# A change to a kernel

A Trainium2 kernel in Tile for eight cores. Each change is traced through the code before it is run; then its result is given, and at the end why.

## The inputs

From the reference program:

~~~python
D_MODEL = 1024
BATCH = 1
SEQ = 256
DEPTH = 1
MIX_WIDTH = D_MODEL
HGRN_WIDTH = MIX_WIDTH // 2
HGRN_HEADS = 4
HGRN_HEAD_DIM = HGRN_WIDTH // HGRN_HEADS
HGRN_CHUNK = 64
POOL_WIDTH = MIX_WIDTH - HGRN_WIDTH
POOL_WINDOWS = (2, 4, 8, 16)
POOL_GROUP = POOL_WIDTH // len(POOL_WINDOWS)
IN_PROJ_WIDTH = 4 * HGRN_WIDTH + POOL_WIDTH
N_MEM = 256
XATTN_HEADS = 4
XATTN_HEAD_DIM = D_MODEL // XATTN_HEADS
N_EXPERTS = 32
TOP_K = 4
D_EXPERT = D_MODEL
SWIGLU_LIMIT = 7.0
SWIGLU_ALPHA = 1.702
MOE_BLOCK = 256
DEEPNORM_ALPHA = (2.0 * DEPTH) ** 0.25
DEEPNORM_BETA = (8.0 * DEPTH) ** -0.25
LN_EPS = 1e-5
RMS_EPS = 1e-6
kernel_name = "hgrn2_pool_memxattn_moe_deepnorm"
_drawn_inputs = setup_float32
def setup_float32(seed: int = 0) -> dict:
    key = jax.random.key(0)
    ks = jax.random.split(key, 24)
    f32 = jnp.float32
    nrm = lambda k, shape, s: jax.random.normal(k, shape, f32) * s
    L, D, E, F = DEPTH, D_MODEL, N_EXPERTS, D_EXPERT
    return {
        "x": nrm(ks[0], (BATCH, SEQ, D), 1.0),
        "mem": nrm(ks[1], (BATCH, N_MEM, D), 1.0),
        "w_in": nrm(ks[2], (L, D, IN_PROJ_WIDTH), D ** -0.5),
        "lb_logits": nrm(ks[3], (L + 1, HGRN_WIDTH), 1.0),
        "hgrn_norm_w": 1.0 + nrm(ks[4], (L, HGRN_WIDTH), 0.02),
        "w_pool": nrm(ks[5], (L, len(POOL_WINDOWS), POOL_GROUP, POOL_GROUP), POOL_GROUP ** -0.5),
        "pool_scale": 1.0 + nrm(ks[6], (L, POOL_WIDTH), 0.1),
        "w_out": nrm(ks[7], (L, MIX_WIDTH, D), MIX_WIDTH ** -0.5 * DEEPNORM_BETA),
        "ln1_w": 1.0 + nrm(ks[8], (L, D), 0.02),
        "ln1_b": nrm(ks[9], (L, D), 0.02),
        "w_xq": nrm(ks[10], (L, D, D), D ** -0.5),
        "w_xk": nrm(ks[11], (L, D, D), D ** -0.5),
        "w_xv": nrm(ks[12], (L, D, D), D ** -0.5 * DEEPNORM_BETA),
        "w_xo": nrm(ks[13], (L, D, D), D ** -0.5 * DEEPNORM_BETA),
        "ln2_w": 1.0 + nrm(ks[14], (L, D), 0.02),
        "ln2_b": nrm(ks[15], (L, D), 0.02),
        "w_router": nrm(ks[16], (L, D, E), D ** -0.5),
        "b_router": nrm(ks[17], (L, E), 0.01),
        "w1": nrm(ks[18], (L, E, D, 2 * F), D ** -0.5),
        "b1": nrm(ks[19], (L, E, 2 * F), 0.02),
        "w2": nrm(ks[20], (L, E, F, D), F ** -0.5 * DEEPNORM_BETA),
        "b2": nrm(ks[21], (L, E, D), 0.02),
        "ln3_w": 1.0 + nrm(ks[22], (L, D), 0.02),
        "ln3_b": nrm(ks[23], (L, D), 0.02),
    }
def setup_float32(seed=0):
    import zlib
    import numpy as np
    out = dict(_drawn_inputs(seed))
    spreads = {}
    factors = {'hgrn_norm_w': 3.66,
     'b_router': 3.906,
     'b1': 8.0,
     'b2': 6.47,
     'ln3_w': 2.827,
     'ln3_b': 2.91}
    for name, (base, spread) in spreads.items():
        noise = np.random.default_rng([zlib.crc32(name.encode()), seed]).standard_normal(out[name].shape)
        drawn = base * np.exp(spread * noise) if base else spread * noise
        out[name] = __import__('jax').numpy.asarray(drawn.astype(out[name].dtype))
    for name, factor in factors.items():
        out[name] = (out[name] * factor).astype(out[name].dtype)
    return out
def setup_inputs():
    return {k: jnp.asarray(v).astype(jnp.bfloat16) for k, v in setup_float32(0).items()}
~~~

## The kernel

This version passes the check below. Parts that the changes do not touch are left out, as marked.

~~~python
import numpy as np
import concourse.bass as bass
from concourse import mybir
BF = mybir.dt.bfloat16
F32 = mybir.dt.float32
A = mybir.AluOpType
AF = mybir.ActivationFunctionType
X = mybir.AxisListType.X
G8 = [list(range(8))]
ALPHA = 2.0 ** 0.25
CAP = 64
def input_shard_spec():
    C = ("core_a", "core_b", "hbm")
    H = ("core_b", "hbm")
    return {
        "w1": (None, C, None, None),
        "w2": (None, C, None, None),
        "b1": (None, C, None),
        "lb_logits": (None, H),
        "hgrn_norm_w": (None, H),
        "w_pool": (None, H, None, None),
        "pool_scale": (None, H),
# ... lines 23 to 28 left out
def _tables():
# ... lines 30 to 36 left out
    PM = np.stack([pools[r % 4] for r in range(8)]).astype(np.float32)
# ... lines 38 to 41 left out
def kernel(tc, ins, outs):
# ... lines 43 to 54 left out
    P = es.enter_context(tc.sbuf_pool(name="P", bufs=1))
    MP = es.enter_context(tc.sbuf_pool(name="MP", bufs=1))
    esp, es1 = ExitStack(), ExitStack()
    PS = esp.enter_context(tc.psum_pool(name="PS", bufs=1))
    def ps(shape, dt=F32, name="ps"):
        return PS.tile(shape, dt, tag="ps", bufs=6, name=name)
    def pb(shape, dt=F32, name="pb"):
        return PS.tile(shape, dt, tag="bg", bufs=2, name=name)
    KB = 1024
# ... lines 64 to 68 left out
    def at(reg, shape, dt, name):
        n = 1
        for d in shape[1:]:
            n *= d
        n *= 4 if dt == F32 else 2
        n = (n + 31) // 32 * 32
        cur = cursor[reg]
        off = cur[0]
        cur[0] += n
        assert cur[0] <= cur[1], (reg, name, cur)
        return MP.tile(shape, dt, offset=off, name=name)
    mm = nc.tensor.matmul
    V, S, GP = nc.vector, nc.scalar, nc.gpsimd
    def after(b, a):
        tc.add_manual_dep(b.ins, a.ins.name, mybir.DependencyInfo(mybir.DependencyClass.NoSync, mybir.DependencyReason.DATA), reason="order")
    rcv = at("dst", [128, 8, 8, 32], BF, "rcv")
    x1a = at("dst", [128, 8, 8, 16, 2], BF, "x1a")
    rs1 = P.tile([128, 2], F32, name="rs1")
    xar = P.tile([128, 8, 4, 32], BF, name="xar")
    x2t = P.tile([128, 2, 1024], BF, name="x2t")
    gal = P.tile([128, 2, 34], F32, name="gal")
# ... lines 90 to 92 left out
    wi = ins["w_in"][0].rearrange("(c p) n -> p c n", p=128)
    def load(dst, src):
        nc.sync.dma_start(out=dst, in_=src)
    def load_win(j, off):
        load(win[:, :, j * 128:(j + 1) * 128], wi[:, :, bass.ds(off, 128)])
    lbr = at("pre", [128, 2, 128], BF, "lbr")
    prs = P.tile([3, 128], BF, name="prs")
    prm_r = P.tile([112, 128], BF, name="prm_r")
# ... lines 101 to 103 left out
    flg = P.tile([128, 2], F32, name="flg")
# ... lines 105 to 111 left out
    brr = P.tile([16, 32], BF, name="brr")
# ... lines 113 to 136 left out
    cst = P.tile([128, 384], BF, name="cst")
    idn = cst[:, 0:128]
    Ut = cst[:, 128:256]
    ones_b = cst[:, 256:384]
    NW, NM = 9 * 128, 8 * 128
    tab = at("pre", [128, NW + NM], BF, "tab")
    Wt = tab[:, 0:NW]
    Mt = tab[:, NW:NW + NM]
    zero = GP.to_reg(0.0)
    def keep(dst, src, pattern, op, base, cm):
        GP.affine_select(dst, src, pattern, op, zero, base=base, channel_multiplier=cm)
    GP.memset(ones_b, 1.0)
    keep(idn, ones_b, [[-1, 128]], A.is_equal, 0, 1)
    warm = P.tile([128, 128], BF, name="warm")
    GP.memset(warm[:], 0.0)
    GP.memset(Mt, 0.0)
    keep(Wt[:, 896:1024], ones_b, [[-1, 128]], A.is_gt, 0, 1)
    keep(Wt[:, 1024:1152], ones_b, [[1, 128]], A.is_ge, 0, -1)
# ... lines 155 to 173 left out
    def stream(dst, src):
        d = nc.sync.dma_start(out=dst, in_=src)
        if len(hist) >= depth[0]:
            tc.add_manual_dep(
                d.ins, hist[-depth[0]].ins.name,
                mybir.DependencyInfo(mybir.DependencyClass.Sync, mybir.DependencyReason.DATA),
                reason="stream depth",
            )
        hist.append(d)
    w1t, w2t, last = {}, {}, {}
    def load_w1(e, off):
        w1t[e] = MP.tile([128, 8, 2048], BF, name=f"w1_{e}", offset=off * KB)
        src = ins["w1"][0, e].rearrange("(c p) f -> p c f", p=128)
        for j in range(8):
            for k in (0, 4):
                stream(w1t[e][:, k:k + 4, j * 256:(j + 1) * 256], src[:, k:k + 4, j * 256:(j + 1) * 256])
    def load_w2(e, off):
        w2t[e] = MP.tile([128, 8, 1024], BF, name=f"w2_{e}", offset=off * KB)
        src = ins["w2"][0, e].rearrange("(c p) f -> p c f", p=128)
        for j in range(4):
            for k in (0, 4):
                stream(w2t[e][:, k:k + 4, j * 256:(j + 1) * 256], src[:, k:k + 4, j * 256:(j + 1) * 256])
    load_w1(0, 0)
    load_w2(0, 32)
    pw = ps([128, 128], F32, "pw")
    for i in range(20):
        mm(pw[:], warm[:, 0:128], warm[:, 0:128], start=True, stop=True)
    def transpose_tok(src, dst, alloc):
        for th in range(2):
            for q in range(2):
                pt = alloc([128, 4, 128], BF, "pt")
                for c in range(4):
                    nc.tensor.transpose(pt[:, c, :], src[:, th, (q * 4 + c) * 128:(q * 4 + c + 1) * 128], idn)
                eng = V.tensor_copy if (th + q) % 2 == 0 else S.copy
                eng(dst[:, q * 4:q * 4 + 4, th * 128:(th + 1) * 128], pt[:])
    xT = at("hg", [128, 8, 256], BF, "xT")
    transpose_tok(xtok, xT, ps)
    pp = ps([128, 4], BF, "pp")
    nc.tensor.transpose(pp[:, 0:3], prs[:], idn[0:3, 0:3])
    psc3 = P.tile([128, 3], F32, name="psc3")
    V.tensor_copy(psc3[:], pp[:, 0:3])
    omlc = P.tile([128, 2], F32, name="omlc")
    V.tensor_tensor(omlc[:, 1:2], psc3[:, 1:2], psc3[:, 0:1], A.subtract)
    S.activation(omlc[:, 0:1], omlc[:, 1:2], AF.Sigmoid)
    lbd = at("pre", [128, 3, 128], F32, "lbd")
    V.tensor_tensor(lbd[:, 0, :], lbr[:, 0, :], lbr[:, 1, :], A.subtract)
    S.activation(lbd[:, 1, :], lbd[:, 0, :], AF.Sigmoid)
    S.activation(lbd[:, 2, :], lbd[:, 0, :], AF.Sigmoid, scale=-1.0)
    lb_r, oml_r = lbd[:, 1, :], lbd[:, 2, :]
    pf = ps([128, 2, 128], F32, "pf")
# ... lines 224 to 231 left out
    kT = at("hs", [128, 256], BF, "kT")
    ksig = S.activation(kT[:], pfT[:], AF.Sigmoid, scale=-1.0)
    pl1 = S.preload_act_table_set("natural_log_exp_and_others")
    after(pl1, ksig)
    V.tensor_tensor(lf[:], lf[:], oml_r.unsqueeze(1).broadcast_to([128, 2, 128]), A.mult)
    V.tensor_tensor(lf[:], lf[:], lb_r.unsqueeze(1).broadcast_to([128, 2, 128]), A.add)
    S.activation(lf[:], lf[:], AF.Ln)
    lfh = at("hs", [128, 2, 128], BF, "lfh")
    lfl = at("hs", [128, 2, 128], BF, "lfl")
    V.tensor_copy(lfh[:], lf[:])
    V.tensor_tensor(lfl[:], lf[:], lfh[:], A.subtract)
    pq = ps([128, 256], F32, "pq")
    for c in range(8):
# ... lines 245 to 252 left out
    vt = at("hs", [128, 2, 128], BF, "vt")
    S.copy(vt[:], pvg[:, :, 0, :])
    gw = at("hs", [128, 2, 128], F32, "gw")
    ge = at("hs", [128, 2, 128], F32, "ge")
    V.tensor_scalar(ge[:], pvg[:, :, 1, :], -80.0, None, A.max)
    S.activation(ge[:], ge[:], AF.Exp, scale=-1.0)
    S.activation(ge[:], ge[:], AF.Ln, bias=1.0)
    S.activation(ge[:], ge[:], AF.Exp, scale=-1.0)
    V.tensor_tensor(gw[:], ge[:], pvg[:, :, 1, :], A.mult)
    GP.tensor_tensor(gw[:], gw[:], nwr[:].unsqueeze(1).broadcast_to([128, 2, 128]), A.mult)
    Eb = at("hg", [128, 2, 8, 128], BF, "Eb")
    Qb = at("hg", [128, 2, 8, 128], BF, "Qb")
    Kb = at("hg", [128, 2, 8, 128], BF, "Kb")
    for th in range(2):
        for q in range(2):
# ... lines 268 to 271 left out
            elif th == 0:
                rng = [(512, 1024, 0)]
            else:
                rng = [(512, 896, 0), (1024, 1152, 384)]
            for (a, b, o0) in rng:
                mm(fl[:, o0:o0 + b - a], lfh[:, th, :], Wt[:, a:b], start=True, stop=False)
                mm(fl[:, o0:o0 + b - a], lfl[:, th, :], Wt[:, a:b], start=False, stop=True)
            S.activation(Eb[:, th, q * 4:q * 4 + 4, :], pe_[:], AF.Exp)
            sl = slice(q * 4, q * 4 + 4)
            V.tensor_tensor(Qb[:, th, sl, :], Eb[:, th, sl, :], qT[:, th * 128:(th + 1) * 128].unsqueeze(1).broadcast_to([128, 4, 128]), A.mult)
            (V if q == 0 else GP).tensor_tensor(Kb[:, th, sl, :], Eb[:, th, sl, :], kT[:, th * 128:(th + 1) * 128].unsqueeze(1).broadcast_to([128, 4, 128]), A.mult)
    Pm = at("hg", [128, 2, 8, 128], BF, "Pm")
    P7 = at("hs", [128, 128], BF, "P7")
    Mv = Mt.rearrange("p (l t) -> p l t", l=8)
    for th in range(2):
        for q in range(2):
            pp_ = ps([128, 4, 128], F32, "pp_")
            for i in range(4):
                l = q * 4 + i
                if l < 7:
                    mm(pp_[:, i, :], Kb[:, th, l, :], Qb[:, th, l, :], start=True, stop=True)
                else:
                    mm(pp_[:, i, :], kT[:, th * 128:(th + 1) * 128], qT[:, th * 128:(th + 1) * 128], start=True, stop=True)
            V.tensor_tensor(Pm[:, th, q * 4:q * 4 + 4, :], pp_[:], Mv[:, q * 4:q * 4 + 4, :], A.mult)
    p7 = ps([128, 128], F32, "p7")
    mm(p7[:], Kb[:, 0, 7, :], Qb[:, 1, 7, :], start=True, stop=True)
    S.copy(P7[:], p7[:])
    po = ps([128, 2, 128], F32, "po")
    for th in range(2):
        for l in range(8):
            mm(po[:, th, :], Pm[:, th, l, :], vt[:, th, :], start=(l == 0), stop=(l == 7 and th == 0))
        if th == 1:
            mm(po[:, 1, :], P7[:], vt[:, 0, :], start=False, stop=True)
    ssq = at("hs", [128, 4], F32, "ssq")
    junk = at("hs", [128, 128], F32, "junk")
    for th in range(2):
        S.activation(junk[:], po[:, th, :], AF.Square, accum_out=ssq[:, th:th + 1])
    V.tensor_scalar(ssq[:, 0:2], ssq[:, 0:2], 1.0 / 128, 1e-6, A.mult, A.add)
    S.activation(ssq[:, 2:4], ssq[:, 0:2], AF.Ln)
    S.activation(ssq[:, 2:4], ssq[:, 2:4], AF.Exp, scale=-0.5)
    hr = at("hs", [128, 2, 128], BF, "hr")
    for th in range(2):
        V.scalar_tensor_tensor(hr[:, th, :], po[:, th, :], ssq[:, 2 + th:3 + th], gw[:, th, :], A.mult, A.mult)
    psf = P.tile([128, 1], F32, name="psf")
    V.tensor_tensor(psf[:], psc3[:, 2:3], flg[:, 1:2], A.mult)
    ppl = ps([128, 256], F32, "ppl")
    for th in range(2):
        mm(ppl[:], vt[:, th, :], pmt[:, th, :], start=(th == 0), stop=(th == 1))
    pol = at("hs", [128, 256], BF, "pol")
    S.copy(pol[:], ppl[:])
    ppo = ps([128, 256], F32, "ppo")
    mm(ppo[:], wpl[:], pol[:], start=True, stop=True)
    hpl = at("hs", [128, 256], F32, "hpl")
    V.tensor_scalar(hpl[:], ppo[:], psf[:, 0:1], None, A.mult)
    pht = ps([128, 2, 128], BF, "pht")
    for th in range(2):
        nc.tensor.transpose(pht[:, th, :], hr[:, th, :], idn)
    blk = at("hs", [128, 256], BF, "blk")
    V.scalar_tensor_tensor(blk[:], pht[:].rearrange("p a b -> p (a b)"), flg[:, 0:1], hpl[:], A.mult, A.add)
    xown = P.tile([128, 8, 32], BF, name="xown")
    V.tensor_copy(xown[:], xT[:, :, bass.ds(pidv * 32, 32)])
    prt = at("hg", [128, 8, 256], BF, "prt")
    for q in range(4):
        pm_ = ps([128, 2, 256], F32, "pm_")
        for i in range(2):
            c = q * 2 + i
            mm(pm_[:, i, :], wout[:, c * 128:(c + 1) * 128], blk[:], start=True, stop=True)
        (V.tensor_copy if q % 2 == 0 else S.copy)(prt[:, 2 * q:2 * q + 2, :], pm_[:])
    x1a_in = x1a[:].rearrange("p c r q h -> p c r (q h)")
    cc1 = es1.enter_context(tc.collective(replica_groups=G8, shared_outs=[rcv[:], x1a_in, rs1[:], xar[:], x2t[:], gal[:]], sems=6))
    sem1 = list(cc1.sems)
    def send(cc, sem, dst, src, **kw):
        inc = cc.remote_dma_broadcast_einops(dst, src, remote_sem=sem, **kw)
        return lambda: cc.wait_inc(sem, inc, acquire=[dst])
    send(cc1, sem1[0], rcv[:], prt[:], rearrange="R p c (S t) -> S p R c t")()
    pr1 = ps([128, 8, 32], F32, "pr1")
    for r in range(8):
        last["pr1"] = mm(pr1[:].rearrange("p c t -> p (c t)"), idn, rcv[:, r].rearrange("p c t -> p (c t)"), start=(r == 0), stop=(r == 7))
    epsc = P.tile([128, 1], F32, name="epsc")
    GP.memset(epsc[:], 1e-5)
    onesf = P.tile([128, 128], F32, name="onesf")
    GP.memset(onesf[:], 1.0 / 1024)
    def bt(ap):
        return ap.unsqueeze(1).broadcast_to([128, 8, 32])
    def bc(ap):
        return ap.unsqueeze(2).broadcast_to([128, 8, 32])
    def row_stats(r, tag):
        sq = P.tile([128, 8, 32], F32, tag="ln_sq", name="ln_sq")
        S.activation(sq[:], r[:], AF.Square)
        st = P.tile([128, 2, 32], F32, tag="ln_st", name="ln_st")
        V.reduce_sum(st[:, 0, :], r[:].rearrange("p c t -> p t c"), X)
        V.reduce_sum(st[:, 1, :], sq[:].rearrange("p c t -> p t c"), X)
        pt_ = ps([16, 2, 2], F32, "pt_")
        for hh in range(2):
            for k in range(2):
                mm(pt_[:, k, hh:hh + 1], st[:, k].rearrange("p (q h) -> p h q", h=2)[:, hh, :], onesf[:, 0:1], start=True, stop=True)
        ms = P.tile([16, 2, 2], F32, name=f"ms_{tag}")
        t_ = P.tile([16, 4, 2], F32, name=f"mt_{tag}")
        V.tensor_copy(ms[:], pt_[:])
        V.tensor_tensor(t_[:, 0, :], ms[:, 0, :], ms[:, 0, :], A.mult)
        V.scalar_tensor_tensor(t_[:, 1, :], ms[:, 1, :], 1e-5, t_[:, 0, :], A.add, A.subtract)
        S.activation(t_[:, 2, :], t_[:, 1, :], AF.Ln)
        S.activation(ms[:, 1, :], t_[:, 2, :], AF.Exp, scale=-0.5)
        return st, ms
    def norm_bg(r, st, i, outp):
        pT = ps([128, 2, 32], F32, "pT")
        mm(pT[:].rearrange("p a t -> p (a t)"), onesf[:], st[:].rearrange("p a t -> p (a t)"), start=True, stop=True)
        mv = P.tile([128, 4, 32], F32, tag="ln_mv", name="ln_mv")
        V.tensor_copy(mv[:, 0:2, :], pT[:])
        GP.tensor_tensor(mv[:, 2, :], mv[:, 0, :], mv[:, 0, :], A.mult)
        GP.tensor_tensor(mv[:, 3, :], mv[:, 1, :], mv[:, 2, :], A.subtract)
        GP.tensor_scalar(mv[:, 3, :], mv[:, 3, :], 1e-5, None, A.add)
        S.activation(mv[:, 1, :], mv[:, 3, :], AF.Ln)
        S.activation(mv[:, 1, :], mv[:, 1, :], AF.Exp, scale=-0.5)
        GP.tensor_tensor(outp, r[:], bt(mv[:, 0, :]), A.subtract)
        GP.tensor_tensor(outp, outp, bt(mv[:, 1, :]), A.mult)
        GP.tensor_tensor(outp, outp, bc(lnp(2 * i)), A.mult)
        GP.tensor_tensor(outp, outp, bc(lnp(2 * i + 1)), A.add)
    r1 = P.tile([128, 8, 32], F32, name="r1")
    r1b = at("as", [128, 8, 32], BF, "r1b")
    V.scalar_tensor_tensor(r1b[:], xown[:], ALPHA, pr1[:], A.mult, A.add)
    V.scalar_tensor_tensor(r1[:], xown[:], ALPHA, pr1[:], A.mult, A.add)
    wait_x1 = send(cc1, sem1[1], x1a_in, r1b[:], repeat="R p c t -> S p c R t")
    st1, ms1 = row_stats(r1, "1")
# ... lines 396 to 399 left out
    pp2 = pb([128, 112], BF, "pp2")
    nc.tensor.transpose(pp2[:], prm_r[:], idn[0:112, 0:112])
    prm = P.tile([128, 112], F32, name="prm")
    V.tensor_copy(prm[:], pp2[:])
    b1c = prm[:, 0:64].rearrange("p (e c) -> p e c", e=4)
    def lnp(i):
        return prm[:, 64 + 8 * i:72 + 8 * i]
    mT = at("mt", [128, 8, 256], BF, "mT")
    transpose_tok(mtok, mT, pb)
    kh = at("as", [128, 2, 256], BF, "kh")
    vh = at("as", [128, 2, 256], BF, "vh")
    def head_cols(w_, d_):
        p_ = pb([128, 2, 256], F32, "pkv")
        for dc in range(2):
            for c in range(8):
                m_ = mm(p_[:, dc, :], w_[:, c, dc * 128:(dc + 1) * 128], mT[:, c, :], start=(c == 0), stop=(c == 7))
                if dc == 0 and c == 0:
                    first = m_
        S.copy(d_[:], p_[:])
        return first
    head_cols(wk, kh)
    wqT = at("wt", [128, 2, 8, 128], BF, "wqT")
    for dc in range(2):
        for q in range(2):
            pt = pb([128, 4, 128], BF, "ptq")
            for c in range(4):
                nc.tensor.transpose(pt[:, c, :], wq[:, q * 4 + c, dc * 128:(dc + 1) * 128], idn)
            S.copy(wqT[:, dc, q * 4:q * 4 + 4, :], pt[:])
    bwc = P.tile([128, 8, 2], BF, name="bwc")
    V.tensor_copy(bwc[:, :, 0], lnp(1))
# ... lines 430 to 434 left out
    qbc = P.tile([128, 2, 2, 128], BF, name="qbc")
# ... lines 436 to 442 left out
    bA = at("a0", [128, 2, 256], F32, "bA")
    S.copy(bA[:, 0, :], pba[:, 0, :])
    S.mul(bA[:, 1, :], pba[:, 1, :], 1.0 / 1024)
    Am = at("wt", [128, 8, 256], BF, "Am")
    for q in range(4):
        p_ = pb([128, 2, 256], F32, "pA")
        for i in range(2):
            c = q * 2 + i
            for dc in range(2):
                a_ = mm(p_[:, i, :], wqT[:, dc, c, :], kh[:, dc, :], start=(dc == 0), stop=(dc == 1))
                if c == 0 and dc == 0:
                    after(a_, last["pr1"])
            V.scalar_tensor_tensor(Am[:, c, :], p_[:, i, :], prm[:, 64 + c:65 + c], bA[:, 1, :], A.mult, A.subtract)
    norm_bg(r1, st1, 0, x1[:])
# ... lines 457 to 463 left out
        p_ = pb([128, 512], F32, "pB")
# ... lines 465 to 471 left out
    b16c = P.tile([128, 8, 16], F32, name="b16c")
# ... lines 473 to 476 left out
    rbias = P.tile([16, 32], F32, name="rbias")
# ... lines 478 to 481 left out
    wmn = P.tile([128, 32], F32, name="wmn")
# ... lines 483 to 504 left out
        p_ = ps([128, 2, 256], F32, "pxa")
# ... lines 506 to 515 left out
    r2 = P.tile([128, 8, 32], F32, name="r2")
    r2b = P.tile([128, 8, 32], BF, name="r2b")
# ... lines 518 to 537 left out
    gts = P.tile([16, 2, 34], F32, name="gts")
# ... lines 539 to 542 left out
    for hh in range(2):
        S.activation(ex[:, hh, :], lg[:, hh, :], AF.Exp, bias=rs[:, hh:hh + 1])
        V.scalar_tensor_tensor(gts[:, hh, 0:32], lg[:, hh, :], m8[:, hh, 3:4], ex[:, hh, :], A.is_ge, A.mult, accum_out=rs[:, 2 + hh:3 + hh])
    V.reciprocal(rs[:, 4:6], rs[:, 2:4])
# ... lines 547 to 553 left out
    x2 = P.tile([128, 8, 32], F32, name="x2")
    norm_bg(r2, st2, 1, x2[:])
    x2h = P.tile([128, 8, 32], BF, name="x2h")
    x2l = P.tile([128, 8, 32], BF, name="x2l")
    GP.tensor_scalar(x2h[:], x2[:], ALPHA, None, A.mult)
    V.scalar_tensor_tensor(x2l[:], x2[:], ALPHA, x2h[:], A.mult, A.subtract)
    pw2 = ps([128, 512], F32, "pw2")
    for i in range(26):
        f_ = mm(pw2[:, 0:384], idn, cst[:], start=True, stop=True)
        if i == 0:
            after(f_, t_)
    m4 = P.tile([128, 2, 4], BF, name="m4")
    g4 = P.tile([128, 2, 4], F32, name="g4")
    V.tensor_copy(g4[:], gal[:, :, bass.ds(pidv * 4, 4)])
    V.tensor_scalar(m4[:], g4[:], 0.0, None, A.is_gt)
    ppos = ps([128, 2, 4], F32, "ppos")
    mm(ppos[:, 0, :], Ut, m4[:, 0, :], start=True, stop=True)
    mm(ppos[:, 1, :], Ut, m4[:, 1, :], start=True, stop=False)
    mm(ppos[:, 1, :], ones_b, m4[:, 0, :], start=False, stop=True)
    pos = P.tile([128, 2, 4], F32, name="pos")
    V.tensor_scalar(pos[:], m4[:], -4096.0, 4096.0, A.mult, A.add)
    V.tensor_tensor(pos[:], pos[:], ppos[:], A.add)
    pcnt = ps([128, 4], F32, "pcnt")
    for hh in range(2):
        mm(pcnt[:], ones_b, m4[:, hh, :], start=(hh == 0), stop=(hh == 1))
    iot = P.tile([128, CAP], F32, name="iot")
    GP.iota(iot[:], [[1, CAP]], base=0, channel_multiplier=0, allow_small_or_imprecise_dtypes=True)
    Sel = at("sel", [128, 8, CAP], BF, "Sel")
    V.tensor_tensor(Sel[:], iot[:].unsqueeze(1).broadcast_to([128, 8, CAP]), pos[:].rearrange("p h e -> p (h e)").unsqueeze(2).broadcast_to([128, 8, CAP]), A.is_equal)
    Sv = Sel[:].rearrange("p (h e) s -> p h (e s)", h=2)
    for hh in range(2):
        V.tensor_scalar(x2t[:, hh, :], x2t[:, hh, :], gal[:, hh, 32:33], gal[:, hh, 33:34], A.subtract, A.mult)
    xg = P.tile([128, 8, 4 * CAP], BF, name="xg")
    for c in range(8):
        p_ = ps([128, 256], F32, "pxg")
        for hh in range(2):
            mm(p_[:], x2t[:, hh, c * 128:(c + 1) * 128], Sv[:, hh, :], start=(hh == 0), stop=(hh == 1))
        if c % 2 == 0:
            V.tensor_scalar(xg[:, c, :], p_[:], prm[:, 80 + c:81 + c], prm[:, 88 + c:89 + c], A.mult, A.add)
        else:
            S.activation(xg[:, c, :], p_[:], AF.Identity, scale=prm[:, 80 + c:81 + c], bias=prm[:, 88 + c:89 + c])
    ovf = P.tile([128, 1], F32, name="ovf")
    ovi = P.tile([128, 1], mybir.dt.int32, name="ovi")
    V.reduce_max(ovf[:], pcnt[:], X)
    V.tensor_scalar(ovi[:], ovf[:], float(CAP), None, A.is_gt)
    g16 = P.tile([16, 2, 32], BF, name="g16")
    GP.tensor_copy(g16[:], gts[:, :, 0:32])
    Gw = at("sel", [128, 8, CAP], BF, "Gw")
    GP.tensor_tensor(Gw[:], Sel[:], g4[:].rearrange("p h e -> p (h e)").unsqueeze(2).broadcast_to([128, 8, CAP]), A.mult)
    Gv = Gw[:].rearrange("p (h e) s -> p h (e s)", h=2)
    GT = P.tile([128, 2, 8, 16, 2], BF, name="GT")
    pgt = ps([128, 2, 2, 128], BF, "pgt")
    for pr_ in range(2):
        for hh in range(2):
            nc.tensor.transpose(pgt[:, pr_, hh, :], Gv[:, hh, pr_ * 128:(pr_ + 1) * 128], idn)
    for pr_ in range(2):
        S.copy(GT[:, pr_].rearrange("p r q h -> p h r q"), pgt[:, pr_].rearrange("p h (r q) -> p h r q", q=16))
    pg4 = ps([32, 2, 16], BF, "pg4")
    for hh in range(2):
        nc.tensor.transpose(pg4[:, hh, :], g16[:, hh, :], idn[0:16, 0:16])
    gT = P.tile([32, 16, 2], BF, name="gT")
    S.copy(gT[:].rearrange("p q h -> p h q"), pg4[:])
    load_w1(1, 48)
    load_w2(1, 80)
    load_w1(2, 96)
    depth[0] = 6
    load_w2(2, 128)
    esp.close()
    PL = es.enter_context(tc.psum_pool(name="PL", bufs=1))
    def ps(shape, dt=F32, name="ps"):
        return PL.tile(shape, dt, tag="ps", bufs=4, name=name)
    hT = {}
    def up(e):
        hT[e] = P.tile([128, 8, CAP], BF, tag="hT", bufs=3, name=f"hT{e}")
        for hf in range(2):
            p_ = [ps([128, 4, CAP], F32, "pg"), ps([128, 4, CAP], F32, "pl")]
            for part in range(2):
                for f in range(4):
                    ff = part * 8 + hf * 4 + f
                    for c in range(8):
                        mm(p_[part][:, f, :], w1t[e][:, c, ff * 128:(ff + 1) * 128], xg[:, c, e * CAP:(e + 1) * CAP], start=(c == 0), stop=(c == 7))
            swiglu(hT[e][:, hf * 4:hf * 4 + 4, :], p_[0][:], p_[1][:], b1c[:, e, hf * 4:hf * 4 + 4], b1c[:, e, 8 + hf * 4:12 + hf * 4], 4, CAP)
    def swiglu(dst, pg, pl, ba, bl, nf, n):
        u = P.tile([128, nf, n], F32, tag="u", name="u")
        l = P.tile([128, nf, n], F32, tag="l", name="l")
        sg = P.tile([128, nf, n], F32, tag="sg", name="sg")
        def bb(k):
            return (ba, bl)[k].unsqueeze(2).broadcast_to([128, nf, n])
        V.tensor_tensor(u[:], pg, bb(0), A.add)
        V.tensor_scalar(u[:], u[:], 7.0, None, A.min)
        last["sig"] = S.activation(sg[:], u[:], AF.Sigmoid, scale=1.702)
        V.tensor_tensor(l[:], pl, bb(1), A.add)
        V.tensor_scalar(l[:], l[:], 7.0, -7.0, A.min, A.max)
        V.scalar_tensor_tensor(l[:], l[:], 1.0, u[:], A.add, A.mult)
        V.tensor_tensor(dst, l[:], sg[:], A.mult)
    yp = at("fin", [128, 2, 1024], BF, "yp")
    def down(pr_, q):
        e0 = pr_ * 2
        p_ = ps([128, 256], F32, "py")
        co = q * 256
        prev = None
        for f in range(8):
            for e in (e0, e0 + 1):
                b0 = (e % 2) * 64
                cur = mm(p_[b0:b0 + 64, :], hT[e][:, f, :], w2t[e][:, f, co:co + 256], start=(f == 0), stop=(f == 7), tile_position=(0, b0))
                if prev is not None:
                    after(cur, prev)
                prev = cur
        (V.tensor_copy if q % 2 == 0 else S.copy)(yp[:, pr_, co:co + 256], p_[:])
    up(0)
    b2s = at("fin", [32, 1024], BF, "b2s")
    nc.sync.dma_start(out=b2s[:], in_=ins["b2"][0])
    brow = at("fin", [128, 256], BF, "brow")
    for k in range(4):
        nc.sync.dma_start(out=brow[32 * k:32 * k + 32, :], in_=ins["ln3_b"][0, 256 * k:256 * k + 256].partition_broadcast(32))
    load_w1(3, 144)
    up(1)
    up(2)
    for q in range(4):
        down(0, q)
    load_w2(3, 32)
    pcs = []
    for q in range(4):
        p_ = PL.tile([128, 2, 256], F32, tag="acc", bufs=4, name="pc")
        pcs.append(p_)
        for i in range(2):
            c = q * 2 + i
            mm(p_[:, i, :], yp[:, 0, c * 128:(c + 1) * 128], GT[:, 0].rearrange("p r q h -> p (r q h)"), start=(i == 0), stop=False)
    NO = 256 - CAP
    NH = NO // 2
    ws = [at("fin", [128, 8, 2, 128], BF, "ws0")]
    posE = at("fin", [128, 2, 1], F32, "posE")
    g4E = at("fin", [128, 2, 1], F32, "g4E")
    b1E = at("fin", [128, 2, 1], F32, "b1E")
    xgo = at("fin", [128, 8, NO], BF, "xgo")
    SelO = at("fin", [128, 2, NO], BF, "SelO")
    GwO = at("fin", [128, 2, NO], BF, "GwO")
    iotO = at("fin", [128, NO], BF, "iotO")
    hTo = at("og", [128, 8, NO], BF, "hTo")
    ypo = at("og", [128, 2, 1024], BF, "ypo")
    GTo = at("og", [128, 2, 8, 16, 2], BF, "GTo")
    rv = nc.values_load(ovi[0:1, 0:1], min_val=0, max_val=1)
    with tc.If(rv > 0, preferred_fallthrough_block=False):
        GP.iota(iotO[:], [[1, NO]], base=CAP, channel_multiplier=0, allow_small_or_imprecise_dtypes=True)
        with tc.For_i(0, 4) as e:
            V.tensor_copy(posE[:], pos[:, :, bass.ds(e, 1)])
# ... lines 700 to 703 left out
            for c in range(8):
                p_ = ps([128, NO], F32, "pxo")
                for hh in range(2):
                    mm(p_[:], x2t[:, hh, c * 128:(c + 1) * 128], SelO[:, hh, :], start=(hh == 0), stop=(hh == 1))
                V.tensor_scalar(xgo[:, c, :], p_[:], prm[:, 80 + c:81 + c], prm[:, 88 + c:89 + c], A.mult, A.add)
            w1s = ins["w1"][0].rearrange("e (c p) (k f n) -> p e c k f n", p=128, k=2, f=8)
            with tc.For_i(0, 8) as f:
                w_ = ws[0]
                for k in range(2):
                    GP.dma_start(out=w_[:, :, k, :].unsqueeze(1).unsqueeze(3), in_=w1s[:, bass.ds(e, 1), :, k, bass.ds(f, 1), :])
                    V.tensor_copy(b1E[:, k:k + 1, :], b1c[:, bass.ds(e, 1), bass.ds(f + 8 * k, 1)])
                p_ = ps([128, 2, NO], F32, "puo")
# ... lines 716 to 720 left out
            with tc.For_i(0, 1024, 256) as q:
                w_ = ws[0][:].rearrange("p c k n -> p c (k n)")
                GP.dma_start(out=w_.unsqueeze(1), in_=w2s[:, bass.ds(e, 1), :, bass.ds(q, 256)])
                p_ = ps([NH, 2, 256], F32, "pdo")
                for g in range(2):
                    for f in range(8):
                        mm(p_[:, g, :], hTo[:, f, g * NH:(g + 1) * NH], w_[:, f, :], start=(f == 0), stop=(f == 7))
                S.copy(ypo[0:NH, :, bass.ds(q, 256)], p_[:])
            pt = ps([NH, 2, 2, 128], BF, "pto")
            for g in range(2):
                for hh in range(2):
                    nc.tensor.transpose(pt[:, g, hh, :], GwO[:, hh, g * NH:(g + 1) * NH], idn)
            for g in range(2):
                S.copy(GTo[0:NH, g].rearrange("p r q h -> p h r q"), pt[:, g].rearrange("p h (r q) -> p h r q", q=16))
            for c in range(8):
                for g in range(2):
                    mm(pcs[c // 2][:, c % 2, :], ypo[0:NH, g, c * 128:(c + 1) * 128], GTo[0:NH, g].rearrange("p r q h -> p (r q h)"), start=False, stop=False)
    dgw = at("fin", [128, 8, 128], BF, "dgw")
    for c in range(8):
        V.tensor_scalar(dgw[:, c, :], idn, prm[:, 96 + c:97 + c], None, A.mult)
    wng = at("fin", [128, 4, 260], BF, "wng")
    V.memset(wng[:, :, 256:257], 1.0 / 1024)
    for j in range(2):
        p_ = ps([128, 512], F32, "pwn")
        mm(p_[:], ones_b, dgw[:, j * 4:j * 4 + 4, :].rearrange("p c t -> p (c t)"), start=True, stop=True)
        S.mul(wng[:, 2 * j:2 * j + 2, 0:256], p_[:].rearrange("p (a b) -> p a b", a=2), -1.0 / 1024)
    up(3)
    pl3 = S.preload_act_table_set("natural_log_exp_and_others")
    after(pl3, last["sig"])
    ypart = at("fin", [128, 8, 256], BF, "ypart")
    parts = [(0, 4), (4, 6), (6, 8)]
    yrcs = [at("fin", [128, 8, c1 - c0, 32], BF, f"yrc{k}") for k, (c0, c1) in enumerate(parts)]
    r3b = P.tile([128, 8, 32], BF, name="r3b")
    sq3 = P.tile([128, 8, 32], BF, name="sq3")
    ogs = [at("og", [64, 8, 256], BF, f"og{k}") for k in range(2)]
    cc2 = es1.enter_context(tc.collective(replica_groups=G8, shared_outs=[y_[:] for y_ in yrcs] + [o_[:] for o_ in ogs], sems=5))
    sem2 = list(cc2.sems)
    waits = []
    for q in range(4):
        down(1, q)
        for i in range(2):
            c = q * 2 + i
            mm(pcs[q][:, i, :], yp[:, 1, c * 128:(c + 1) * 128], GT[:, 1].rearrange("p r q h -> p (r q h)"), start=False, stop=(i == 1))
        V.tensor_copy(ypart[:, 2 * q, :], pcs[q][:, 0, :])
        S.copy(ypart[:, 2 * q + 1, :], pcs[q][:, 1, :])
        if q >= 1:
            k = q - 1
            c0, c1 = parts[k]
            waits.append(send(cc2, sem2[k], yrcs[k][:], ypart[:, c0:c1, :], rearrange="R p c (S t) -> S p R c t"))
    po3 = ps([128, 260], F32, "po3")
    for k in range(3):
        c0, c1 = parts[k]
        yr = yrcs[k]
        pr3 = ps([128, c1 - c0, 32], F32, "pr3")
        fl3 = pr3[:].rearrange("p c t -> p (c t)")
        mm(fl3, idn, x2h[:, c0:c1, :].rearrange("p c t -> p (c t)"), start=True, stop=False)
        mm(fl3, idn, x2l[:, c0:c1, :].rearrange("p c t -> p (c t)"), start=False, stop=False)
        for c in range(c0, c1):
            mm(pr3[:, c - c0, :], b2s[:, c * 128:(c + 1) * 128], gT[:].rearrange("p q h -> p (q h)"), start=False, stop=False)
        waits[k]()
        for r in range(8):
            mm(fl3, idn, yr[:, r].rearrange("p c t -> p (c t)"), start=False, stop=(r == 7))
        S.activation(sq3[:, c0:c1, :], pr3[:], AF.Square)
        V.tensor_copy(r3b[:, c0:c1, :], pr3[:])
        for c in range(c0, c1):
            for b in range(4):
                mm(po3[32 * b:32 * b + 32, 0:257], r3b[:, c, :], wng[:, b, 0:257], start=(c == 0), stop=False, tile_position=(0, 32 * b))
        for c in range(c0, c1):
            b = c // 2
            mm(po3[32 * b:32 * b + 32, (c % 2) * 128:(c % 2) * 128 + 128], r3b[:, c, :], dgw[:, c, :], start=False, stop=False, tile_position=(0, 32 * b))
        for c in range(c0, c1):
            for b in range(4):
                mm(po3[32 * b:32 * b + 32, 257:258], sq3[:, c, :], wng[:, b, 256:257], start=False, stop=(c == 7), tile_position=(0, 32 * b))
    ms3 = P.tile([128, 6], F32, name="ms3")
    V.tensor_copy(ms3[:, 0:2], po3[:, 256:258])
    V.scalar_tensor_tensor(ms3[:, 3:4], ms3[:, 0:1], ms3[:, 0:1], ms3[:, 1:2], A.mult, A.subtract)
    S.activation(ms3[:, 4:5], ms3[:, 3:4], AF.Ln, scale=-1.0, bias=epsc[:, 0:1])
    S.activation(ms3[:, 5:6], ms3[:, 4:5], AF.Exp, scale=-0.5)
    obr = at("fin", [128, 256], BF, "obr")
    V.scalar_tensor_tensor(obr[:], po3[:, 0:256], ms3[:, 5:6], brow[:], A.mult, A.add)
    ow = [send(cc2, sem2[3 + k], ogs[k][:], obr[64 * k:64 * k + 64, :], repeat="R p f -> S p R f") for k in range(2)]
    ov = out.rearrange("(r t) (k f) -> k t r f", t=32, k=4)
    for k in range(2):
        ow[k]()
        for i in range(2):
            eng = nc.sync if i == 0 else nc.scalar
            eng.dma_start(out=ov[2 * k + i], in_=ogs[k][32 * i:32 * i + 32])
    es1.close()
    es.close()
~~~

## The check

Each version is built for the chip and then run in the instruction-level simulator with its race detector on. The run must end, and the outputs must be finite and agree with the reference within bounds. A version can fail by a data race, a semaphore race, a deadlock, NaN or inf, wrong values, a read of memory that it has not written, or a refusal by the build. The simulator fills memory that was never written with NaN and refuses most reads of bytes that still belong to an earlier tile. Tile gives a tile its slot at its first write; tiles of one tag take their slots in the order in which the code first writes them, while other ready work may be reordered; a deadlock over slots is found when the kernel is built.

## Change 1, to the kernel above

~~~diff
--- before.py
+++ after.py
@@ -307,8 +307,7 @@
     for th in range(2):
         S.activation(junk[:], po[:, th, :], AF.Square, accum_out=ssq[:, th:th + 1])
     V.tensor_scalar(ssq[:, 0:2], ssq[:, 0:2], 1.0 / 128, 1e-6, A.mult, A.add)
-    S.activation(ssq[:, 2:4], ssq[:, 0:2], AF.Ln)
-    S.activation(ssq[:, 2:4], ssq[:, 2:4], AF.Exp, scale=-0.5)
+    GP.tensor_scalar(ssq[:, 2:4], ssq[:, 0:2], -0.5, None, A.pow)
     hr = at("hs", [128, 2, 128], BF, "hr")
     for th in range(2):
         V.scalar_tensor_tensor(hr[:, th, :], po[:, th, :], ssq[:, 2 + th:3 + th], gw[:, th, :], A.mult, A.mult)
@@ -370,8 +369,7 @@
         V.tensor_copy(ms[:], pt_[:])
         V.tensor_tensor(t_[:, 0, :], ms[:, 0, :], ms[:, 0, :], A.mult)
         V.scalar_tensor_tensor(t_[:, 1, :], ms[:, 1, :], 1e-5, t_[:, 0, :], A.add, A.subtract)
-        S.activation(t_[:, 2, :], t_[:, 1, :], AF.Ln)
-        S.activation(ms[:, 1, :], t_[:, 2, :], AF.Exp, scale=-0.5)
+        GP.tensor_scalar(ms[:, 1, :], t_[:, 1, :], -0.5, None, A.pow)
         return st, ms
     def norm_bg(r, st, i, outp):
         pT = ps([128, 2, 32], F32, "pT")
@@ -674,11 +672,11 @@
     load_w2(3, 32)
     pcs = []
     for q in range(4):
-        p_ = PL.tile([128, 2, 256], F32, tag="acc", bufs=4, name="pc")
-        pcs.append(p_)
-        for i in range(2):
-            c = q * 2 + i
-            mm(p_[:, i, :], yp[:, 0, c * 128:(c + 1) * 128], GT[:, 0].rearrange("p r q h -> p (r q h)"), start=(i == 0), stop=False)
+        pcs.append(PL.tile([128, 2, 256], F32, tag="acc", bufs=4, name="pc"))
+    def acc(c):
+        return pcs[c % 4][:, c // 4, :]
+    for c in range(8):
+        mm(acc(c), yp[:, 0, c * 128:(c + 1) * 128], GT[:, 0].rearrange("p r q h -> p (r q h)"), start=(c < 4), stop=False)
     NO = 256 - CAP
     NH = NO // 2
     ws = [at("fin", [128, 8, 2, 128], BF, "ws0")]
@@ -734,19 +732,18 @@
                 S.copy(GTo[0:NH, g].rearrange("p r q h -> p h r q"), pt[:, g].rearrange("p h (r q) -> p h r q", q=16))
             for c in range(8):
                 for g in range(2):
-                    mm(pcs[c // 2][:, c % 2, :], ypo[0:NH, g, c * 128:(c + 1) * 128], GTo[0:NH, g].rearrange("p r q h -> p (r q h)"), start=False, stop=False)
+                    mm(acc(c), ypo[0:NH, g, c * 128:(c + 1) * 128], GTo[0:NH, g].rearrange("p r q h -> p (r q h)"), start=False, stop=False)
     dgw = at("fin", [128, 8, 128], BF, "dgw")
     for c in range(8):
         V.tensor_scalar(dgw[:, c, :], idn, prm[:, 96 + c:97 + c], None, A.mult)
     wng = at("fin", [128, 4, 260], BF, "wng")
     V.memset(wng[:, :, 256:257], 1.0 / 1024)
+    V.memset(wng[:, :, 257:258], -1.0 / 1024)
     for j in range(2):
         p_ = ps([128, 512], F32, "pwn")
         mm(p_[:], ones_b, dgw[:, j * 4:j * 4 + 4, :].rearrange("p c t -> p (c t)"), start=True, stop=True)
         S.mul(wng[:, 2 * j:2 * j + 2, 0:256], p_[:].rearrange("p (a b) -> p a b", a=2), -1.0 / 1024)
     up(3)
-    pl3 = S.preload_act_table_set("natural_log_exp_and_others")
-    after(pl3, last["sig"])
     ypart = at("fin", [128, 8, 256], BF, "ypart")
     parts = [(0, 4), (4, 6), (6, 8)]
     yrcs = [at("fin", [128, 8, c1 - c0, 32], BF, f"yrc{k}") for k, (c0, c1) in enumerate(parts)]
@@ -756,48 +753,80 @@
     cc2 = es1.enter_context(tc.collective(replica_groups=G8, shared_outs=[y_[:] for y_ in yrcs] + [o_[:] for o_ in ogs], sems=5))
     sem2 = list(cc2.sems)
     waits = []
-    for q in range(4):
-        down(1, q)
+    chain = [None]
+    def cm(*a, **k):
+        m_ = mm(*a, **k)
+        if chain[0] is not None:
+            after(m_, chain[0])
+        chain[0] = m_
+        return m_
+    def down1(q, g, p_):
+        for f in range(4 * g, 4 * g + 4):
+            for e in (2, 3):
+                b0 = (e % 2) * 64
+                cm(p_[b0:b0 + 64, :], hT[e][:, f, :], w2t[e][:, f, q * 256:q * 256 + 256], start=(f == 0), stop=(f == 7), tile_position=(0, b0))
+        if g == 1:
+            (V.tensor_copy if q % 2 == 0 else S.copy)(yp[:, 1, q * 256:q * 256 + 256], p_[:])
+    def combine(q):
         for i in range(2):
             c = q * 2 + i
-            mm(pcs[q][:, i, :], yp[:, 1, c * 128:(c + 1) * 128], GT[:, 1].rearrange("p r q h -> p (r q h)"), start=False, stop=(i == 1))
-        V.tensor_copy(ypart[:, 2 * q, :], pcs[q][:, 0, :])
-        S.copy(ypart[:, 2 * q + 1, :], pcs[q][:, 1, :])
+            cm(acc(c), yp[:, 1, c * 128:(c + 1) * 128], GT[:, 1].rearrange("p r q h -> p (r q h)"), start=False, stop=(c >= 4))
+            (V.tensor_copy if i == 0 else S.copy)(ypart[:, c, :], acc(c))
         if q >= 1:
             k = q - 1
             c0, c1 = parts[k]
             waits.append(send(cc2, sem2[k], yrcs[k][:], ypart[:, c0:c1, :], rearrange="R p c (S t) -> S p R c t"))
+    def inject(k):
+        c0, c1 = parts[k]
+        pr3 = ps([128, c1 - c0, 32], F32, "pr3")
+        fl3 = pr3[:].rearrange("p c t -> p (c t)")
+        cm(fl3, idn, x2h[:, c0:c1, :].rearrange("p c t -> p (c t)"), start=True, stop=False)
+        cm(fl3, idn, x2l[:, c0:c1, :].rearrange("p c t -> p (c t)"), start=False, stop=False)
+        for c in range(c0, c1):
+            cm(pr3[:, c - c0, :], b2s[:, c * 128:(c + 1) * 128], gT[:].rearrange("p q h -> p (q h)"), start=False, stop=False)
+        return pr3, fl3
+    py = []
+    for q in range(4):
+        py.append(ps([128, 256], F32, "py"))
+        down1(q, 0, py[q])
+        if q >= 1:
+            combine(q - 1)
+        down1(q, 1, py[q])
+    pr3s = [inject(k) for k in range(3)]
+    combine(3)
+    def norm3(k):
+        c0, c1 = parts[k]
+        for c in range(c0, c1):
+            for b in range(4):
+                cm(po3[32 * b:32 * b + 32, 0:258], r3b[:, c, :], wng[:, b, 0:258], start=(c == 0), stop=False, tile_position=(0, 32 * b))
+        for c in range(c0, c1):
+            b = c // 2
+            cm(po3[32 * b:32 * b + 32, (c % 2) * 128:(c % 2) * 128 + 128], r3b[:, c, :], dgw[:, c, :], start=False, stop=False, tile_position=(0, 32 * b))
+        for c in range(c0, c1):
+            for b in range(4):
+                cm(po3[32 * b:32 * b + 32, 258:259], sq3[:, c, :], wng[:, b, 256:257], start=False, stop=(c == 7), tile_position=(0, 32 * b))
     po3 = ps([128, 260], F32, "po3")
     for k in range(3):
         c0, c1 = parts[k]
         yr = yrcs[k]
-        pr3 = ps([128, c1 - c0, 32], F32, "pr3")
-        fl3 = pr3[:].rearrange("p c t -> p (c t)")
-        mm(fl3, idn, x2h[:, c0:c1, :].rearrange("p c t -> p (c t)"), start=True, stop=False)
-        mm(fl3, idn, x2l[:, c0:c1, :].rearrange("p c t -> p (c t)"), start=False, stop=False)
-        for c in range(c0, c1):
-            mm(pr3[:, c - c0, :], b2s[:, c * 128:(c + 1) * 128], gT[:].rearrange("p q h -> p (q h)"), start=False, stop=False)
+        pr3, fl3 = pr3s[k]
         waits[k]()
         for r in range(8):
-            mm(fl3, idn, yr[:, r].rearrange("p c t -> p (c t)"), start=False, stop=(r == 7))
+            cm(fl3, idn, yr[:, r].rearrange("p c t -> p (c t)"), start=False, stop=(r == 7))
+        V.tensor_copy(r3b[:, c0:c1, :], pr3[:])
         S.activation(sq3[:, c0:c1, :], pr3[:], AF.Square)
-        V.tensor_copy(r3b[:, c0:c1, :], pr3[:])
-        for c in range(c0, c1):
-            for b in range(4):
-                mm(po3[32 * b:32 * b + 32, 0:257], r3b[:, c, :], wng[:, b, 0:257], start=(c == 0), stop=False, tile_position=(0, 32 * b))
-        for c in range(c0, c1):
-            b = c // 2
-            mm(po3[32 * b:32 * b + 32, (c % 2) * 128:(c % 2) * 128 + 128], r3b[:, c, :], dgw[:, c, :], start=False, stop=False, tile_position=(0, 32 * b))
-        for c in range(c0, c1):
-            for b in range(4):
-                mm(po3[32 * b:32 * b + 32, 257:258], sq3[:, c, :], wng[:, b, 256:257], start=False, stop=(c == 7), tile_position=(0, 32 * b))
-    ms3 = P.tile([128, 6], F32, name="ms3")
-    V.tensor_copy(ms3[:, 0:2], po3[:, 256:258])
-    V.scalar_tensor_tensor(ms3[:, 3:4], ms3[:, 0:1], ms3[:, 0:1], ms3[:, 1:2], A.mult, A.subtract)
-    S.activation(ms3[:, 4:5], ms3[:, 3:4], AF.Ln, scale=-1.0, bias=epsc[:, 0:1])
-    S.activation(ms3[:, 5:6], ms3[:, 4:5], AF.Exp, scale=-0.5)
+        if k < 2:
+            norm3(k) if k == 0 else None
+        else:
+            norm3(1)
+            norm3(2)
+    ms3 = P.tile([128, 2], F32, name="ms3")
+    mt3 = P.tile([128, 3], F32, name="mt3")
+    V.tensor_copy(mt3[:], po3[:, 256:259])
+    V.scalar_tensor_tensor(ms3[:, 0:1], mt3[:, 0:1], mt3[:, 1:2], mt3[:, 2:3], A.mult, A.add)
+    GP.tensor_scalar(ms3[:, 1:2], ms3[:, 0:1], 1e-5, -0.5, A.add, A.pow)
     obr = at("fin", [128, 256], BF, "obr")
-    V.scalar_tensor_tensor(obr[:], po3[:, 0:256], ms3[:, 5:6], brow[:], A.mult, A.add)
+    V.scalar_tensor_tensor(obr[:], po3[:, 0:256], ms3[:, 1:2], brow[:], A.mult, A.add)
     ow = [send(cc2, sem2[3 + k], ogs[k][:], obr[64 * k:64 * k + 64, :], repeat="R p f -> S p R f") for k in range(2)]
     ov = out.rearrange("(r t) (k f) -> k t r f", t=32, k=4)
     for k in range(2):
~~~

### Trace

1. Hunks in order.
 - The head norm's Ln/Exp pair on `ssq` becomes one GpSimd `pow`.
 - `row_stats` gets the same swap, from `t_[:, 1, :]` to `ms[:, 1, :]`.
 - The `acc` tiles are remapped: `acc(c)` is `pcs[c % 4][:, c // 4, :]`, with `start=(c < 4)`. The overflow loop follows.
 - `wng` gains column 257, set to -1/1024. `pl3` and its dependency go.
 - The tail is split into `down1`, `combine`, `inject` and `norm3`, chained by `cm`. Tag `ps` now holds `py` x4, `pr3` x3 and `po3`.
 - The final statistics use `mt3`, a 2-column `ms3` and a GpSimd `pow`.

2. `GP.tensor_scalar(ssq[:, 2:4], ssq[:, 0:2], -0.5, None, A.pow)`: does it touch PSUM, which GpSimd cannot reach? `ssq` comes from `at("hs", ...)`, so it is SBUF and fp32. Columns 0:2 are written by both Square accumulations and then scaled with 1e-6 added, so the base is positive. Columns 2:4 are read by `ssq[:, 2 + th:3 + th]` as before. (v)^-0.5 equals exp(-0.5 ln v). Whether this engine's `pow` is accepted is not stated by the Trainium skill; the operand form matches the printed `GP.tensor_scalar(mv[:, 3, :], mv[:, 3, :], 1e-5, None, A.add)`.

3. `row_stats`: `t_[:, 1, :]` is (E[x²] + 1e-5) - mean², written by Vector. GpSimd overwrites `ms[:, 1, :]`, which that Vector instruction also reads. Can the overwrite come too early? It reads `t_[:, 1, :]`, so it follows that instruction by its data dependency. `t_[:, 2, :]` now has no writer, and its only printed reader was removed.

4. `acc` mapping. A `pc` tile is 2 x 256 fp32 = 2048 bytes, one bank; tag `acc` 4 plus tag `ps` 4 gives 8 banks.
 - c=0: `pcs[0]` half 0, start. c=3: `pcs[3]` half 0, start. c=4: `pcs[0]` half 1, no start. c=7: `pcs[3]` half 1, no start.
 - Is half 1 accumulated onto old data? The start at c=0 clears the bits of the whole bank on all four quadrants, so c=4 finds clear bits at columns 256:512 and overwrites. The Trainium skill's PSUM page gives this as the idiom of one `first_mm` per bank with disjoint columns.
 - No second start reaches a `pcs` bank: the overflow loop and `combine` both pass `start=False`. The overflow loop uses `acc(c)` too, so the halves agree.

5. `combine`, with `stop=(c >= 4)`. For c=0 the Vector copy reads `acc(0)` after a matmul with no stop, while `acc(4)` of the same bank is still to come. Is an open group unreadable? The PSUM page says `last_mm` has no observable effect and that a synchronised read in mid-accumulation is allowed. A builder rule against it is not printed; previously the stop on a bank's second half preceded every read of that bank, so this is the newest kind of read here.
 - Bank conflict: in combine(2), `acc(4)` writes bank `pcs[0]`, read earlier by Vector for `ypart[:, 0, :]`. They share a tile, and Tile serialises two engines on one bank, so PE waits for the copy. `acc(5)` against the Scalar copy of `acc(1)` is alike.

6. `down1` loops. q=0: g=0 runs f 0..3 on e=2,3, outputs at partitions 0:64 and 64:128, start at f=0. Nothing is combined. g=1 runs f 4..7, stop at 7, then Vector copies to `yp[:, 1, 0:256]`.
 - q=1: g=0 on `py[1]`, then combine(0) reads `yp[:, 1, 0:256]`, already written; g=1 copies by Scalar.
 - q=3: g=0, combine(2), g=1. Then three injects, then combine(3), which reads columns 768:1024.
 - The two half-partition groups start in different quadrants, so neither clears the other's bits. The intervening `combine` matmuls use other banks.

7. Sends. combine(1) sends channels 0..3, written by combine(0) and combine(1). combine(2) sends 4..5, combine(3) sends 6..7. `waits` fills in order 0, 1, 2 and is called only after combine(3). Can a core wait before its peers are able to send? Every send is written before `waits[0]()`, and the chain puts no remote wait ahead of them. Semaphores `sem2[0..2]` keep one send and one wait each.

8. Slots of tag `ps`, 4 buffers. First writes are ordered py0, py1, py2, py3, pr3_0, pr3_1, pr3_2, po3.
 - pr3_0 needs py0's slot, free after its Vector copy; pr3_1 needs py1's; pr3_2 needs py2's; po3 needs py3's, free after the Scalar copy in `down1(3, 1)`.
 - Could the chain place a slot's user before the releasing event? Each copy depends only on matmuls earlier in the chain, and py3's copy does not need `inject`. The three pr3 tiles plus po3 then hold exactly four slots, and no later `ps` tile is printed.
 - Ahead of py0, `up(3)` uses pg/pl tiles, freed by `swiglu` independently of the chain. No cycle appears.

9. `inject`: the start matmul covers all columns of each `pr3`, each in its own bank; later writes add. `x2h`, `x2l`, `b2s` and `gT` are all written before, under the same names. The received blocks add later, with stop at r=7. The Vector copy and Scalar Square share the `pr3` bank and are serialised as one tensor.

10. `norm3`. Trip k=0 runs norm3(0) over c 0..3; k=1 runs none; k=2 runs norm3(1) then norm3(2). All eight c values occur once, c=0 first.
 - At c=0 each b starts its own quadrant over columns 0:258. Column 258 is first written without start, so its clear bit makes it overwrite. Column 259 is never written and never read.
 - `wng[:, b, 0:258]`: 0:256 by `S.mul`, 256 and 257 by two memsets; all bytes written. The `dgw` matmuls add at b = c // 2 into columns whose bits are set.
 - One row group, four column tiles: the bank may be shared at disjoint partitions.

11. Final statistics. `mt3` takes columns 256:259: mean, -mean, E[x²]. `V.scalar_tensor_tensor` forms mean·(-mean) + E[x²], the variance. GpSimd then forms (var + 1e-5)^-0.5 in SBUF. `obr` uses `ms3[:, 1:2]`, the column just written. The sign matches: the old code formed mean² - E[x²] and negated it by `scale=-1.0`.

12. Leftovers. `epsc` is written with no printed reader left; an unused tile is harmless. Removing `pl3` leaves Square and copies after the last sigmoid, and the compiler loads a table where one is needed. Pool P grows by about 32 bytes per partition from `mt3`. Lines in `_tables` and `input_shard_spec` are left out but feed nothing new.

13. Weighing. No step ended in a fault. The riskiest new access is the copy of `acc(0..3)` out of a bank whose other half is still to be accumulated; it closes on Tile's same-bank serialisation and on the start at `c < 4` being the bank's only one. The lesser doubts are builder acceptance of `pow` on GpSimd and of the unstopped read. The forecast is a pass.

Verdict before the run: it passes the check (chance of passing: 80 in 100).

### Result

The version was refused by the build.

~~~text
AssertionError: tensor_scalar on nc.gpsimd: op0=pow and op1=bypass must each be one of bypass, add, subtract, mult, max, min, is_equal, is_gt, is_ge, is_le, is_lt, the Pool engine's TENSOR_SCALAR op set (neuron-cc: NCC_IXCG966 "Instruction engine check failed (Pool)"; a bit-vector op pair is a Vector-engine-only form there, NCC_IBIR766). not_equal and the bit-vector ops run on nc.vector.tensor_scalar; divide, pow, mod and abs_max on neither engine's tensor_scalar
~~~

## Trying a fix

The message refuses `op0=pow` with `op1=bypass` in `tensor_scalar` on `nc.gpsimd`, because `pow` is outside the listed Pool set, and says that neither engine's `tensor_scalar` has it. The head norm's new `GP.tensor_scalar(ssq[:, 2:4], ssq[:, 0:2], -0.5, None, A.pow)` has exactly this operator pair. The new line in `row_stats` has it too, and the final statistics use `A.add, A.pow`, so all three would be refused. Moving them to Vector cannot help. The repair has to supply (v)^-0.5 with permitted operations: Scalar's `Ln` followed by `Exp` with `scale=-0.5`, as in the passing kernel. The last pair takes the positive variance in `ms3[:, 0:1]` and adds 1e-5 through `epsc`. `pl3` was removed only because `pow` needed no table, so it returns. The tail's restructuring stays.

~~~diff
--- before.py
+++ after.py
@@ -308,5 +308,6 @@
         S.activation(junk[:], po[:, th, :], AF.Square, accum_out=ssq[:, th:th + 1])
     V.tensor_scalar(ssq[:, 0:2], ssq[:, 0:2], 1.0 / 128, 1e-6, A.mult, A.add)
-    GP.tensor_scalar(ssq[:, 2:4], ssq[:, 0:2], -0.5, None, A.pow)
+    S.activation(ssq[:, 2:4], ssq[:, 0:2], AF.Ln)
+    S.activation(ssq[:, 2:4], ssq[:, 2:4], AF.Exp, scale=-0.5)
     hr = at("hs", [128, 2, 128], BF, "hr")
     for th in range(2):
@@ -370,5 +371,6 @@
         V.tensor_tensor(t_[:, 0, :], ms[:, 0, :], ms[:, 0, :], A.mult)
         V.scalar_tensor_tensor(t_[:, 1, :], ms[:, 1, :], 1e-5, t_[:, 0, :], A.add, A.subtract)
-        GP.tensor_scalar(ms[:, 1, :], t_[:, 1, :], -0.5, None, A.pow)
+        S.activation(t_[:, 2, :], t_[:, 1, :], AF.Ln)
+        S.activation(ms[:, 1, :], t_[:, 2, :], AF.Exp, scale=-0.5)
         return st, ms
     def norm_bg(r, st, i, outp):
@@ -745,4 +747,6 @@
         S.mul(wng[:, 2 * j:2 * j + 2, 0:256], p_[:].rearrange("p (a b) -> p a b", a=2), -1.0 / 1024)
     up(3)
+    pl3 = S.preload_act_table_set("natural_log_exp_and_others")
+    after(pl3, last["sig"])
     ypart = at("fin", [128, 8, 256], BF, "ypart")
     parts = [(0, 4), (4, 6), (6, 8)]
@@ -825,5 +829,6 @@
     V.tensor_copy(mt3[:], po3[:, 256:259])
     V.scalar_tensor_tensor(ms3[:, 0:1], mt3[:, 0:1], mt3[:, 1:2], mt3[:, 2:3], A.mult, A.add)
-    GP.tensor_scalar(ms3[:, 1:2], ms3[:, 0:1], 1e-5, -0.5, A.add, A.pow)
+    S.activation(ms3[:, 1:2], ms3[:, 0:1], AF.Ln, bias=epsc[:, 0:1])
+    S.activation(ms3[:, 1:2], ms3[:, 1:2], AF.Exp, scale=-0.5)
     obr = at("fin", [128, 256], BF, "obr")
     V.scalar_tensor_tensor(obr[:], po3[:, 0:256], ms3[:, 1:2], brow[:], A.mult, A.add)
~~~

No printed `pow` remains, and the three pairs use functions and an operand form that already passed. The last `Ln` takes var + 1e-5 without the old sign flip, since `mt3` now yields a positive variance. No tile is added. What the refusal may have hidden is the new tail: reads of `acc(0..3)` before the bank's stop, the `cm` chain against the four `ps` slots, and about 32 bytes more in pool P. Each closes on the printed lines, so a pass is likely. Chance of passing: 83 in 100.

The patched version stopped with an error in the simulator.

~~~text
concourse.bass_interp.WorkerFailure: Worker process crashed during simulation: 1 (exit code 1), 2 (exit code 1), 3 (exit code 1), 4 (exit code 1), 5 (exit code 1), 6 (exit code 1), 7 (exit code 1), 8 (exit code 1)
Worker 1 raised RuntimeError: Attempt to read from psum tensor pc_1643 but that data is in the middle of an accumulation group.
(The other workers' errors are in this exception's `raised`, and on stderr.)
~~~

### A second try, on top of the first

The build now accepts the version, so the `pow` fault is gone and a fault that it hid shows. The message says that a PSUM tensor, `pc_1643`, is read in the middle of an accumulation group. With `pcs[c % 4][:, c // 4, :]`, channels 0 and 4 share a bank. `combine(0)` adds channel 0 with `stop=(c >= 4)`, hence no stop, and at once copies `acc(0)`; the bank's stop comes only in `combine(2)`. The chip allows that read, but the check does not. This repair is to stop each bank before its copies and still send channels 0 to 3 after `combine(1)`. Pairing channels `c // 2` does so, if both matmuls precede both copies. A stop on every channel would instead add channels 4 to 7 after the bank's stop, which no passing line does.

~~~diff
--- before.py
+++ after.py
@@ -677,7 +677,7 @@
         pcs.append(PL.tile([128, 2, 256], F32, tag="acc", bufs=4, name="pc"))
     def acc(c):
-        return pcs[c % 4][:, c // 4, :]
+        return pcs[c // 2][:, c % 2, :]
     for c in range(8):
-        mm(acc(c), yp[:, 0, c * 128:(c + 1) * 128], GT[:, 0].rearrange("p r q h -> p (r q h)"), start=(c < 4), stop=False)
+        mm(acc(c), yp[:, 0, c * 128:(c + 1) * 128], GT[:, 0].rearrange("p r q h -> p (r q h)"), start=(c % 2 == 0), stop=False)
     NO = 256 - CAP
     NH = NO // 2
@@ -775,5 +775,7 @@
         for i in range(2):
             c = q * 2 + i
-            cm(acc(c), yp[:, 1, c * 128:(c + 1) * 128], GT[:, 1].rearrange("p r q h -> p (r q h)"), start=False, stop=(c >= 4))
+            cm(acc(c), yp[:, 1, c * 128:(c + 1) * 128], GT[:, 1].rearrange("p r q h -> p (r q h)"), start=False, stop=(i == 1))
+        for i in range(2):
+            c = q * 2 + i
             (V.tensor_copy if i == 0 else S.copy)(ypart[:, c, :], acc(c))
         if q >= 1:
~~~

Each `pcs` bank now gets its start at its even channel and its stop at its odd one, before either copy, as in the kernel that passed. The overflow loop follows through `acc(c)`, and no slot or byte count changes. `py` and `pr3` carry their stops before their reads, and `po3` stops all four quadrants at c=7, in its last column, as before. What remains is a second fault in the chained tail, beyond the point this run reached, which looks unlikely. Chance of passing: 88 in 100.

The patched version passed the check.

The first try ran without the paired banks and got past the build, so it removed the refusal; the pairing was run only on top of it, its new mapping and its later copies were not tested apart, and the patched version was not run on a chip. The patch cures both faults for the check. The second is a rule of the simulator: channel 0's sum was complete when it was copied, and the chip allows a synchronised read in the middle of a group. It gives up `pow` on GpSimd, the removal of `pl3`, and the spread of neighbouring channels over banks with a copy after each matmul. The first try's "Each closes on the printed lines" was false for `acc(0..3)`.

## Why change 1 failed

The first rule comes from the build's message: an op outside the set allowed for an engine's `tensor_scalar` is refused before any program exists. Before the change, the inverse roots went through Scalar's `Ln` and `Exp`, and the printed `GP.tensor_scalar` lines used only `A.add` and `A.mult`.

The second rule is the simulator's: PSUM data is not read while it is in the middle of its accumulation group. It hid behind the refusal. Before the change, both matmuls of a `pcs` bank, the second with `stop=(i == 1)`, stood ahead of both copies.

On a chip. The build refuses this version, so no program exists and nothing reaches a chip.

The trace in hindsight. Step 2 reached the fatal line and let it go. It left acceptance of `pow` open, then leaned on "the operand form matches the printed `GP.tensor_scalar(mv[:, 3, :], mv[:, 3, :], 1e-5, None, A.add)`". Matching operands prove nothing about the op. Steps 3 and 11 checked order and sign for the other two `pow` lines and did not ask whether the op was legal.

Nothing in the printed passing kernel used `pow`. That could not prove the refusal, but it made a new op at three sites the largest unsupported claim.

Step 5 reached the second fault too. Its reading of the chip's rule holds, but "A builder rule against it is not printed" left the check's own rule open, and the simulator refused the read. Step 13 named both doubts as lesser ones and closed the riskiest access on bank serialisation and the single start, neither of which ends the group. The patched version pairs channels as the passing kernel did and copies after both matmuls.

To carry over. When a change gives an engine's `tensor_scalar` an op that the passing code never uses there, check the op itself against that instruction's set on that engine, apart from operand memory, dtype and order. When it moves a PSUM read ahead of the bank's stop, check that the group is closed, as this simulator requires, apart from whether the engines are kept in order.
